# A change to a kernel

A Trainium2 kernel in Tile. Each change is traced through the code before it is run; then its result is given, and at the end why.

## The inputs

From the reference program:

~~~python
D_MODEL = 1024
BATCH = 1
SEQ = 2048
DEPTH = 1
DEC_BATCH = 8
DEC_SEQ = 8
PAST_LEN = 16384
PAGE_SIZE = 128
H_A = 8
DK_A = 128
DV_A = 128
QK_A = H_A * DK_A
D_A = H_A * DV_A
CHUNK = 64
D_B = 1024
CONV_W = 31
PLE_DIM = 256
EPS = 1e-6
SPLIT_SIZES = (QK_A, QK_A, D_A, D_A, D_B, D_B, D_B, D_MODEL, D_MODEL)
N_IN = sum(SPLIT_SIZES)
SPLIT_POINTS = tuple(int(v) for v in np.cumsum(SPLIT_SIZES)[:-1])
kernel_name = "hybrid_hgrn2_conformer_step"
_first_inputs = setup_inputs
_narrow_inputs = setup_inputs
~~~

The reference program's inputs, by name, type and shape:

~~~text
x_prompt: float32 [1, 2048, 1024]
x_sample: float32 [8, 8, 1024]
state_hgrn: float32 [1, 8, 8, 128, 128]
state_conv: float32 [1, 8, 30, 1024]
p_prompt: float32 [1, 1, 2048, 256]
p_sample: float32 [1, 8, 8, 256]
lb_param: float32 [1, 1024]
norm_mix: float32 [1, 1024]
w_in: float32 [1, 1024, 9216]
b_in: float32 [1, 9216]
gnorm_a: float32 [1, 1024]
w_br_a: float32 [1, 1024, 1024]
conv_w: float32 [1, 31, 1024]
conv_b: float32 [1, 1024]
ln_g: float32 [1, 1024]
ln_b: float32 [1, 1024]
w_br_b: float32 [1, 1024, 1024]
w_o: float32 [1, 1024, 1024]
w_ple: float32 [1, 256, 1024]
w_ple_gate: float32 [1, 1024, 1024]
norm_ple: float32 [1, 1024]
norm_final: float32 [1024]
~~~

## The kernel

This version passes the check below. Parts that the changes do not touch are left out, as marked.

~~~python
import bisect
from contextlib import ExitStack
import concourse.bass as bass
import concourse.tile as tile
from concourse import mybir
from concourse._compat import with_exitstack
from concourse.masks import make_identity
F32 = mybir.dt.float32
F32R = mybir.dt.float32r
I32 = mybir.dt.int32
AF = mybir.ActivationFunctionType
ALU = mybir.AluOpType
PSUM = bass.MemoryType.PSUM
DRAM = bass.MemoryType.DRAM
P = 128
KB = 8
D = 1024
NH = 8
SEQ = 2048
NS = 64
T = SEQ + NS
HALF = 1024
G = 512
CW = 31
# ... lines 25 to 30 stand in the diff
    return bass.AP(t.tensor, t.offset + off, [list(t.ap[0])] + [list(d) for d in dims])
def f32(ap):
    return ap.bitcast(F32)
@with_exitstack
def tile_hybrid_step(
    ctx: ExitStack,
    tc: tile.TileContext,
    x_prompt, x_sample, state_hgrn, state_conv, p_prompt, p_sample, lb_param, norm_mix,
    w_in, b_in, gnorm_a, w_br_a, conv_w, conv_b, ln_g, ln_b, w_br_b, w_o, w_ple,
    w_ple_gate, norm_ple, norm_final,
    y_p, y_s, nh_p, nc_p, nh_s, nc_s,
):
# ... lines 43 to 47 left out
    dram = ctx.enter_context(tc.tile_pool(name="dram", bufs=1, space=DRAM))
    g_dr = dram.tile([D, T], F32, name="g_dr")
    cv_dr = dram.tile([D, T], F32, name="cv_dr")
    zb_dr = dram.tile([D, T], F32, name="zb_dr")
    ma_dr = dram.tile([D, T], F32, name="ma_dr")
    am_dr = dram.tile([D, 2, T], F32, name="am_dr")
    mg_dr = dram.tile([2 * D, T], F32, name="mg_dr")
    const = ctx.enter_context(tc.tile_pool(name="const", bufs=1))
    xres = ctx.enter_context(tc.tile_pool(name="xres", bufs=1))
    st12 = ExitStack()
    wp = st12.enter_context(tc.tile_pool(name="wp", bufs=3, side="right"))
    stg = st12.enter_context(tc.tile_pool(name="stg", bufs=5, side="right"))
    ps_mm = st12.enter_context(tc.tile_pool(name="ps_mm", bufs=3, space=PSUM))
    st1 = ExitStack()
    c1 = st1.enter_context(tc.tile_pool(name="c1", bufs=1))
    h2 = st1.enter_context(tc.tile_pool(name="h2", bufs=2))
    h1 = st1.enter_context(tc.tile_pool(name="h1", bufs=1))
    xp = st1.enter_context(tc.tile_pool(name="xp", bufs=3))
    sm = st1.enter_context(tc.tile_pool(name="sm", bufs=4))
# ... lines 67 to 87 stand in the diff
    nc.vector.memset(epst, EPS)
    onest = const.tile([P, P], F32, name="onest")
    nc.vector.memset(onest, 1.0 / D)
    lbv = c1.tile([P, NH], F32, name="lbv")
    oml = c1.tile([P, NH], F32, name="oml")
    lbt = vcol[:, 72 + 8 * LBP:80 + 8 * LBP]
    lmx = c1.tile([P, NH], F32, name="lmx")
    nc.vector.tensor_copy(lmx, lbt)
    nc.vector.tensor_tensor(out=lbv, in0=lbt, in1=lmx, op=ALU.subtract)
    nc.scalar.activation(out=lbv, in_=lbv, func=AF.Exp)
    nc.vector.reciprocal(out=oml, in_=lbv)
    nc.vector.tensor_tensor(out=oml, in0=oml, in1=lbv, op=ALU.mult)
# ... lines 100 to 107 stand in the diff
        nc.tensor.transpose(tr[:, 32 * j:32 * j + CW], cw_r[:, P * j:P * (j + 1)], ident[0:CW, 0:CW])
    nc.vector.tensor_copy(cw[:, :, 0:CW], tr[:, 0:256].rearrange("p (j i) -> p j i", i=32)[:, :, 0:CW])
    dmask = c1.tile([P, 32], F32, name="dmask")
    nc.vector.tensor_reduce(
        out=dmask, in_=ident.rearrange("p (a t) -> p t a", t=32), axis=mybir.AxisListType.X, op=ALU.add)
    lmask = {}
    for h in (1, 2, 4, 8, 16):
        nb = 16 // h
        red = c1.tile([P, 16], F32, name="red", tag="red", bufs=2)
        nc.vector.tensor_reduce(
            out=red[:, 0:nb], in_=dmask.rearrange("p (b e i) -> p b e i", e=2, i=h)[:, :, 0, :],
            axis=mybir.AxisListType.X, op=ALU.add)
        m = c1.tile([P, 16], I32, name=f"lmask{h}")
        nc.vector.tensor_copy(
            m.rearrange("p (b i) -> p b i", i=h), red[:, 0:nb].unsqueeze(2).broadcast_to([P, nb, h]))
        lmask[h] = m
    smask = c1.tile([NS, 8], F32, name="smask")
    nc.vector.tensor_reduce(
        out=smask, in_=ident[0:NS, 0:NS].rearrange("p (b i) -> p b i", i=8), axis=mybir.AxisListType.X, op=ALU.add)
    lvl = [c1.tile([P, 2, 576], F32, name=f"lvl{i}") for i in range(3)]
    for t in lvl:
        nc.gpsimd.memset(t, 0.0)
    at = c1.tile([P, 4, P], F32, name="at")
    at_s = c1.tile([NS, NS], F32, name="at_s")
    qm = c1.tile([P, 8, NS], F32, name="qm")
    for t in (at, at_s, qm):
        nc.gpsimd.memset(t, 0.0)
    s_all = c1.tile([P, NH, P], F32, name="s_all")
    tails = c1.tile([P, NH, 30], F32, name="tails")
    nc.gpsimd.memset(tails, 0.0)
    d32p = ps_1.tile([P, 5, 96], F32, name="d32p")
    nc.vector.memset(d32p, 0.0)
    units = []
    clock = [0.0]
# ... lines 142 to 148 stand in the diff
    blocks = []
    class Block:
        def __init__(self, src):
            self.src = src
            self.i = len(blocks)
            self.raw = self.hi = self.lo = None
            blocks.append(self)
    def load_raw(b):
        b.raw = wp.tile([P, KB, P], F32, tag="raw", name="raw", bufs=2)
        nc.sync.dma_start(out=b.raw, in_=b.src.rearrange("(k p) c -> p k c", p=P))
    def split_w(b):
        b.hi = wp.tile([P, KB, P], F32R, tag="whi", name="whi")
        b.lo = wp.tile([P, KB, P], F32R, tag="wlo", name="wlo")
        nc.scalar.activation(out=b.hi, in_=b.raw, func=AF.Copy)
        nc.vector.tensor_tensor(out=b.lo, in0=b.raw, in1=f32(b.hi), op=ALU.subtract)
        b.raw = None
    X = {}
    def x_alloc(slot, cap=None):
        cap = cap or (512, 576)[slot]
        X[slot] = (xres.tile([P, KB, cap], F32R, tag=f"x{slot}h", name=f"x{slot}h"),
                   xres.tile([P, KB, cap], F32R, tag=f"x{slot}l", name=f"x{slot}l"))
    xt = {}
    def x_load(b):
        n = P if b < 16 else NS
        t = xp.tile([P, D], F32, tag="xt", name="xt", bufs=4)
        xt[b] = t
        src = x_prompt[0, b * P:(b + 1) * P, :] if b < 16 else x_s2
        nc.sync.dma_start(out=t[0:n], in_=src)
    def x_norm(b):
        n = P if b < 16 else NS
        t = xt[b]
        ss = sm.tile([P, 2], F32, tag="xss", name="xss")
        for e in range(2):
            junk = h1.tile([P, G], F32, tag="kt", name="junk")
            nc.scalar.activation(out=junk[0:n], in_=t[0:n, e * G:(e + 1) * G], func=AF.Square, accum_out=ss[0:n, e:e + 1])
        rs = sm.tile([P, 1], F32, tag="xrs", name="xrs")
# ... lines 185 to 215 stand in the diff
    def store(out, in_, lag=0):
        if lag:
            pend.append((now[0] + lag, out, in_))
        else:
            nc.scalar.dma_start(out=out, in_=in_)
    def flush(i):
        keep = [e for e in pend if e[0] > i]
# ... lines 223 to 226 left out
    def at_time(t, fn, prio=2):
        todo.append((t, prio, len(todo), fn))
    s_state = {}
    class Hgrn:
# ... lines 231 to 235 left out
        def alloc_kq(self):
            if self.kq is None:
                self.kq = h2.tile([P, 2, 576], F32, tag="kq", name="kq")
# ... lines 239 to 255 left out
            pt = ps_1.tile([P, G], F32, tag="tr", name="vtr")
# ... lines 257 to 261 left out
            pt = ps_1.tile([P, G], F32, tag="tr", name="vtr")
            nc.tensor.transpose(pt[0:NS, 0:P], self.vt[:, 512:576], ident)
            nc.scalar.activation(out=self.vs, in_=pt[0:NS, 0:P], func=AF.Copy)
            self.s0 = xp.tile([P, 8, P], F32, tag="xt", name="s0", bufs=4)
            nc.sync.dma_start(out=self.s0, in_=state_hgrn[0, :, self.j].rearrange("b k v -> k b v"))
            self.vm = xp.tile([NS, 8, P], F32, tag="xt", name="vm", bufs=4)
# ... lines 268 to 297 left out
        def mm_diag(self):
# ... lines 299 to 304 left out
        def mm_level(self, h):
            lv = lvl[h.bit_length() % 3]
            kk = self.kq if h == 1 else lv
            if h == 16:
                self.ab = ps_1.tile([P, 4, P], F32, tag="ab", name="ab")
            if h <= 16:
                dst, s = (self.ab, 0) if h == 16 else (d32p, 16 + 16 * h.bit_length())
                for c, nq in self.chunks(h):
                    for b in range(nq):
                        o = P * c + 32 * b
                        nc.tensor.matmul(
                            dst[32 * b:32 * b + 32, c, s:s + 16], lhsT=kk[:, 0, o:o + 32],
                            rhs=lv[:, 1, o:o + 32].rearrange("p (a e i) -> p a e i", e=2, i=h)[:, :, 1, :],
                            start=True, stop=True)
            else:
                for c in range(4):
                    for b in range(64 // h):
                        o = 2 * h * b
                        nc.tensor.matmul(
                            self.ab[o:o + h, c, o + h:o + 2 * h], lhsT=lv[:, 0, P * c + o:P * c + o + h],
                            rhs=lv[:, 1, P * c + o + h:P * c + o + 2 * h], start=True, stop=True)
# ... lines 326 to 331 left out
        def evac_level(self, h):
            m = 4 if h > 4 else self.m
            nb = 16 // h
            src = (view(self.ab, 0, [[P, 4], [16, 1], [1, 16]]) if h == 16 else
                   view(d32p, 16 + 16 * h.bit_length(), [[96, m], [h, nb], [1, h]]))
            nc.vector.copy_predicated(
                view(self.d32, h, [[32, m], [2 * h, nb], [1, h]]),
                view(lmask[h], 0, [[0, m], [h, nb], [1, h]]),
                src)
# ... lines 341 to 362 left out
            pt = ps_1.tile([P, G], F32, tag="tr", name="ktr")
# ... lines 364 to 366 left out
        def k_turn_sample(self):
            self.kts = h1.tile([NS, P], F32, tag="kts", name="kts")
            pt = ps_1.tile([P, G], F32, tag="tr", name="ktr")
            nc.tensor.transpose(pt[0:NS, 0:P], self.kq[:, 0, 512:576], ident)
            nc.scalar.activation(out=self.kts, in_=pt[0:NS, 0:P], func=AF.Copy)
        def mm_kv(self):
            self.kv = ps_1.tile([P, 4, P], F32, tag="kv", name="kv")
            for c in range(4):
                nc.tensor.matmul(self.kv[:, c, :], lhsT=self.kt[:, c, :], rhs=self.v[:, c, :], start=True, stop=True)
        def chain(self):
            j = self.j
            prev = s_state.get(j)
            st = h2.tile([P, 4, P], F32, tag="st", name="st")
# ... lines 380 to 395 left out
        def mm_o(self):
            self.o = ps_1.tile([P, 4, P], F32, tag="o", name="o")
            for c in range(4):
                last = self.s[c] is None
# ... lines 400 to 403 left out
        def norm(self, o, n, m):
            ss = sm.tile([P, 4], F32, tag="oss", name="oss")
            on = h1.tile([P, 4, P], F32, tag="on", name="on")
            for c in range(m):
                nc.scalar.activation(out=on[0:n, c, :], in_=o[0:n, c, :], func=AF.Square, accum_out=ss[0:n, c:c + 1])
            rs = sm.tile([P, 4], F32, tag="ors", name="ors")
# ... lines 410 to 420 left out
            pt = ps_1.tile([P, G], F32, tag="tr", name="otr")
            for c in range(4):
                nc.tensor.transpose(pt[:, P * c:P * (c + 1)], self.on[:, c, :], ident)
            g = stg.tile([P, 576], F32, tag="st", name="gst")
# ... lines 425 to 436 left out
        def sample_state(self, e):
            kv = ps_1.tile([P, 4, P], F32, tag="kv", name="kvs")
# ... lines 439 to 442 left out
            nc.vector.tensor_tensor(out=s0, in0=s0, in1=kv, op=ALU.add)
            if e:
                store(nh_s[0, :, self.j].rearrange("b k v -> k b v"), self.s0, 1)
        def sample_norm(self):
            self.ons = self.norm(self.os, NS, 1)
        def sample_turn(self):
            j = self.j
            pt = ps_1.tile([P, G], F32, tag="tr", name="otr")
            nc.tensor.transpose(pt[:, 0:NS], self.ons[0:NS, 0, :], ident[0:NS, 0:NS])
            g = stg.tile([P, 576], F32, tag="st", name="gst")
            nc.vector.scalar_tensor_tensor(
                out=g[:, 0:NS], in0=pt[:, 0:NS], scalar=vc(GNA, j), in1=self.za[:, 512:576], op0=ALU.mult, op1=ALU.mult)
            store(g_dr[P * j:P * (j + 1), SEQ:T], g[:, 0:NS], 1)
        def plan(self, t0, tv):
            smp = self.smp
            ev = []
            def put(t, *fns):
# ... lines 460 to 473 stand in the diff
            put(8.2, self.chain)
            put(9.0, self.mm_o)
# ... lines 476 to 482 stand in the diff
                put(8.0, self.sample_decay)
                put(9.2, lambda: self.sample_state(0))
                put(9.9, lambda: self.sample_state(1))
            at_time(tv, self.v_turn)
            if self.smp:
                at_time(tv + 1.0, self.v_turn_sample)
    u_prev = {}
    class Conv:
# ... lines 491 to 493 left out
        def evac_gb(self, ps, n):
            self.sg = h1.tile([P, G], F32, tag="sg", name="sg")
            nc.scalar.activation(out=self.sg[:, 0:n], in_=ps[:, 0:n], func=AF.Sigmoid, bias=bias("gb", self.j))
        def evac_ga(self, ps, o, n):
            j = self.j
            if self.u is None:
                self.u = h2.tile([P, 30 + G], F32, tag="u", name="u")
                prev = u_prev.get(j)
                prev = tails[:, j, :] if prev is None else prev
                nc.scalar.activation(out=self.u[:, 0:30], in_=prev, func=AF.Copy)
                if self.smp:
                    self.us = h1.tile([P, 8, 38], F32, tag="us", name="us")
# ... lines 506 to 514 left out
            if n > a:
                nc.vector.scalar_tensor_tensor(
                    out=self.us[:, :, 30:38], in0=ps[:, a:n].rearrange("p (b i) -> p b i", i=8), scalar=bias("ga", j),
                    in1=self.sg[:, a:n].rearrange("p (b i) -> p b i", i=8), op0=ALU.add, op1=ALU.mult)
        def taps(self, i0, i1):
            j = self.j
            if i0 == 0:
                self.acc = h2.tile([P, G], F32, tag="acc", name="acc")
            for i in range(i0, i1):
                w = cw[:, j, i:i + 1]
                if i == 0:
                    nc.vector.tensor_scalar(
                        out=self.acc, in0=self.u[:, 0:G], scalar1=w, scalar2=vc(CB, j), op0=ALU.mult, op1=ALU.add)
                else:
                    nc.vector.scalar_tensor_tensor(
                        out=self.acc, in0=self.u[:, i:i + G], scalar=w, in1=self.acc, op0=ALU.mult, op1=ALU.add)
            if i1 == CW:
                store(cv_dr[P * j:P * (j + 1), self.tok0:self.tok0 + G], self.acc, 1)
        def state_load(self):
# ... lines 534 to 573 stand in the diff
                self.accs = h1.tile([P, 8, 8], F32, tag="accs", name="accs")
            for i in range(i0, i1):
                w = cw[:, j, i:i + 1]
                if i == 0:
                    nc.vector.tensor_scalar(
                        out=self.accs, in0=self.us[:, :, 0:8], scalar1=w, scalar2=vc(CB, j), op0=ALU.mult, op1=ALU.add)
                else:
                    nc.vector.scalar_tensor_tensor(
                        out=self.accs, in0=self.us[:, :, i:i + 8], scalar=w, in1=self.accs, op0=ALU.mult, op1=ALU.add)
            if i1 == CW:
# ... lines 584 to 593 stand in the diff
        step = 0.05
        n = int((t1 - t0) / step)
        ws = [weight(t0 + step * i) for i in range(n)]
        total = sum(ws)
        jobs = [(c, i) for c in convs for i in range(CW)]
        acc, k = 0.0, 0
        for i in range(n):
            acc += ws[i]
            while k < len(jobs) and acc >= total * (k + 0.5) / len(jobs):
                c, tap = jobs[k]
                at_time(t0 + step * i, lambda c=c, tap=tap: c.taps(tap, tap + 1))
                k += 1
        for c, tap in jobs[k:]:
            at_time(t1, lambda c=c, tap=tap: c.taps(tap, tap + 1))
    def spill(dr, j, func, kind, ps, t0, n):
        s = stg.tile([P, 576], F32, tag="st", name="sp")
        nc.scalar.activation(out=s[:, 0:n], in_=ps[:, 0:n], func=func, bias=bias(kind, j))
        store(dr[P * j:P * (j + 1), t0:t0 + n], s[:, 0:n])
# ... lines 612 to 615 left out
    def plan_head(hf, j):
        base = clock[-1]
        parts = halves[hf]
        bl = {}
        for kind in ("f", "q", "v", "za", "zb", "gb", "ga", "ma", "mb"):
            c0 = UNIT_OF[kind] * D + P * j
            bl[kind] = Block(w_in[0][:, c0:c0 + P])
        hg = [Hgrn(j, hf * HALF + G * s, hf == 1 and s == 1) for s in range(2)]
        cv = [Conv(j, hf * HALF + G * s, hf == 1 and s == 1) for s in range(2)]
        def add(kind, part):
            s, t0, c0, n = part
            evac = {
                "f": lambda ps: hg[s].evac_f(ps, c0, n),
                "q": lambda ps: hg[s].evac_q(ps, c0, n),
                "v": lambda ps: hg[s].evac_v(ps, c0, n),
                "za": lambda ps: hg[s].evac_za(ps, c0, n),
                "zb": lambda ps: spill(zb_dr, j, AF.Silu, "zb", ps, t0, n),
                "ma": lambda ps: spill(ma_dr, j, AF.Sigmoid, "ma", ps, t0, n),
                "mb": lambda ps: spill(am_dr[:, 0], j, AF.Sigmoid, "mb", ps, t0, n),
                "gb": lambda ps: cv[s].evac_gb(ps, n),
                "ga": lambda ps: cv[s].evac_ga(ps, c0, n),
            }[kind]
            Unit(n, bl[kind], s, c0, evac)
        if j == 0:
            seq = [(kind, parts[0]) for kind in ("f", "q", "v")] + [
                (kind, p) for kind in ("f", "q", "v") for p in parts[1:]]
        else:
            seq = [(kind, p) for kind in ("f", "q", "v") for p in parts]
        t_q, t_v, t_u = {}, {}, {}
        for kind, part in seq:
            add(kind, part)
            {"q": t_q, "v": t_v, "f": {}}[kind][part[0]] = clock[-1]
        for kind in ("za", "zb"):
            for part in parts:
                add(kind, part)
        for part in parts:
# ... lines 652 to 660 stand in the diff
        length = end - base
        if (hf, j) == (1, NH - 1):
            plan_taps(cv, t_u[0] + 0.1, t_u[0] + 11.0, lambda t: 1.0)
        else:
            plan_taps(cv, t_u[0] + 0.1, t_u[0] + length - 0.1,
                      lambda t: 1.0 if t < b or a + length < t < b + length else TAP_RATIO)
        if hf == 1:
            cv[1].plan_state(t_u[1] + 0.1)
    for hf in range(2):
        for j in range(NH):
            plan_head(hf, j)
    class GLoad:
        def __init__(self, slot, t0, n):
# ... lines 674 to 689 stand in the diff
    def evac_a(dm, t0, n):
        rows = slice(P * dm, P * (dm + 1))
        box = {}
        def pre():
            box["m"] = stg.tile([P, 576], F32, tag="st", name="mal")
            nc.sync.dma_start(out=box["m"][:, 0:n], in_=ma_dr[rows, t0:t0 + n])
        def evac(ps):
            s = box["m"][:, 0:n]
            nc.vector.tensor_tensor(out=s, in0=ps[:, 0:n], in1=s, op=ALU.mult)
            store(am_dr[rows, 1, t0:t0 + n], s, 1)
        return pre, evac
    def evac_b(dm, t0, n):
        rows = slice(P * dm, P * (dm + 1))
        box = {}
        def pre():
            box["m"] = p2["io"].tile([P, 2, G], F32, tag="gate", name="gate", bufs=GATE_BUFS)
            nc.sync.dma_start(out=box["m"][:, :, 0:n], in_=am_dr[rows, :, t0:t0 + n])
        def evac(ps):
            m, a = box["m"][:, 0, 0:n], box["m"][:, 1, 0:n]
            nc.vector.tensor_tensor(out=m, in0=ps[:, 0:n], in1=m, op=ALU.mult)
            nc.vector.tensor_tensor(out=a, in0=m, in1=a, op=ALU.add)
# ... lines 711 to 717 stand in the diff
    first = {}
    for which, w, times, ev in (("a", w_br_a, t_a, evac_a), ("b", w_br_b, t_b, evac_b)):
        for hf in range(2):
# ... lines 721 to 732 stand in the diff
        flush(10 ** 6)
        st1.close()
        st2 = ExitStack()
        p2["st"] = st2
        p2["sb"] = st2.enter_context(tc.tile_pool(name="p2", bufs=1, reuse_waits="tile"))
        p2["io"] = st12.enter_context(tc.tile_pool(name="p2r", bufs=1, side="right", reuse_waits="tile"))
        p2["ps"] = st2.enter_context(tc.tile_pool(name="p2ps", bufs=1, space=PSUM, reuse_waits="tile"))
    def cv_slot(wide):
        return ("cvw", [P, KB, 320], 2) if wide else ("cv", [P, KB, 256], 4)
    class LnGroup:
        def __init__(self, slot, t0, n):
            self.slot, self.t0, self.n = slot, t0, n
        def load(self):
            n, t0 = self.n, self.t0
            tag, shape, bufs = cv_slot(t0 in (256, 1280, 1792))
            self.cv = p2["sb"].tile(shape, F32, tag=tag, name="cv", bufs=bufs)
            nc.sync.dma_start(out=self.cv[:, :, 0:n], in_=cv_dr[:, t0:t0 + n].rearrange("(k p) t -> p k t", p=P))
# ... lines 750 to 759 left out
        def center(self):
            n = self.n
            self.sum = p2["sb"].tile([P, 320], F32, tag="sum", name="sum", bufs=2)
            for k in range(KB):
# ... lines 764 to 767 left out
                else:
                    sq = p2["sb"].tile([P, 320], F32, tag="sq", name="sq", bufs=2)
                    nc.scalar.activation(out=sq[:, 0:n], in_=c, func=AF.Square)
                    nc.gpsimd.tensor_tensor(out=self.sum[:, 0:n], in0=self.sum[:, 0:n], in1=sq[:, 0:n], op=ALU.add)
# ... lines 772 to 775 left out
        def rstd(self):
            n = self.n
            self.rs = p2["sb"].tile([P, 320], F32, tag="rs", name="rs", bufs=2)
            nc.scalar.activation(out=self.rs[:, 0:n], in_=self.vr[:, 0:n], func=AF.Sqrt, bias=epst)
            nc.vector.reciprocal(out=self.rs[:, 0:n], in_=self.rs[:, 0:n])
        def load_z(self):
            n, t0 = self.n, self.t0
            self.z = p2["sb"].tile([P, KB, 320], F32, tag="zb", name="zb")
            nc.sync.dma_start(out=self.z[:, :, 0:n], in_=zb_dr[:, t0:t0 + n].rearrange("(k p) t -> p k t", p=P))
        def scale(self):
            n = self.n
            for k in range(KB):
                c = self.cv[:, k, 0:n]
# ... lines 789 to 845 stand in the diff
    for k in (0, 2):
        at_time(te - 3, lambda k=k: ga[0].load(xp, "xt", [P, D], 4, k, k + 2, 0, G), 3)
# ... lines 848 to 861 stand in the diff
        nc.sync.dma_start(out=r, in_=src[P * k:P * (k + 1), G * e:G * (e + 1)])
        late["r", e, k] = r
    def big_split(hi, lo, k, e):
        r = late["r", e, k]
        nc.scalar.activation(out=hi[:, k, 0:G], in_=r, func=AF.Copy)
        nc.vector.tensor_tensor(out=lo[:, k, 0:G], in0=r, in1=f32(hi[:, k, 0:G]), op=ALU.subtract)
    def open_p3():
        flush(10 ** 6)
        p2["st"].close()
        pool = ctx.enter_context(tc.tile_pool(name="p3w", bufs=1, reuse_waits="tile"))
        late["wo"] = [(pool.tile([P, KB, G], F32R, name=f"woh{e}"), pool.tile([P, KB, G], F32R, name=f"wol{e}"))
# ... lines 873 to 878 left out
    class Out:
# ... lines 880 to 889 left out
        def load(self):
            b, n = self.b, self.n
            if b:
                self.load_m()
            self.h = p3.tile([P, D], F32, tag="h", name="h", bufs=3)
            nc.sync.dma_start(out=self.h[0:n], in_=x_prompt[0, b * P:(b + 1) * P, :] if b < 16 else x_s2)
# ... lines 896 to 909 left out
        def out_proj(self):
# ... lines 911 to 915 left out
            rs = rstd(self.h, n)
# ... lines 917 to 928 left out
        def turn(self):
# ... lines 930 to 943 left out
        def gate(self):
            n, b = self.n, self.b
            for e in range(2):
                pp = self.gemm(self.ph, self.pl, (wph, wpl), e, 2, slice(G * e, G * (e + 1)))
                pg = self.gemm(self.th, self.tl, wg[e], e, KB)
                g = p3.tile([P, G], F32, tag="g", name="g")
                nc.scalar.activation(out=g[0:n], in_=pg[0:n], func=AF.Sigmoid)
                nc.vector.tensor_tensor(out=g[0:n], in0=pp[0:n], in1=g[0:n], op=ALU.mult)
                h = self.h[0:n, e * G:(e + 1) * G]
                nc.vector.tensor_tensor(out=h, in0=g[0:n], in1=h, op=ALU.add)
            rs = rstd(self.h, n)
            nc.vector.scalar_tensor_tensor(
                out=self.h[0:n], in0=self.h[0:n], scalar=rs[0:n], in1=nfin[0:n], op0=ALU.mult, op1=ALU.mult)
            nc.scalar.dma_start(out=y_p[0, b * P:(b + 1) * P, :] if b < 16 else y_s2, in_=self.h[0:n])
    outs = [Out(b) for b in range(17)]
    lns = [LnGroup(s, t0, n) for s, t0, n in (
        (0, 0, 256), (0, 256, 256), (1, 512, 256), (1, 768, 256),
        (0, 1024, 256), (0, 1280, 256), (1, 1536, 256), (1, 1792, 320))]
    at_time(t_a[0] + 6.5, open_p2, 4)
    def ln_plan(g, t0):
        for dt, fn in ((0, g.load), (2, g.mean), (4, g.mean_mm), (5, g.center), (8, g.var_mm), (9, g.rstd),
                       (9.1, g.load_z), (10.5, g.scale)):
            at_time(t0 + dt, fn)
# ... lines 967 to 987 stand in the diff
        slots.setdefault(i, []).append((prio, t, n, fn))
    uses = {}
# ... lines 990 to 996 stand in the diff
        if b + 2 < len(blocks):
            slots.setdefault(i + RAW_LAG, []).append((4, 0.5, b, lambda b=b: load_raw(blocks[b + 2])))
    for i, u in enumerate(units):
        now[0] = i
        for fn in u.pre:
            fn()
        for v in units[i:i + 3]:
            if v.loads:
                v.loads()
                v.loads = None
        ps = ps_mm.tile([P, G], F32, tag="mm", name="mm")
# ... lines 1008 to 1013 stand in the diff
                    start=(k == 0 and w is u.block.hi and x is xh), stop=(k == KB - 1 and w is u.block.lo))
        for _, _, _, fn in sorted(slots.get(i, []), key=lambda e: e[:3]):
            fn()
        for fn in u.post:
            fn()
        u.evac(ps)
        flush(i)
# ... lines 1021 to 1024 left out
    p3 = ctx.enter_context(tc.tile_pool(name="p3", bufs=2, reuse_waits="tile"))
    nfin = p3.tile([P, D], F32, name="nfin", bufs=1)
    wph = p3.tile([P, 2, D], F32R, name="wph", bufs=1)
    wpl = p3.tile([P, 2, D], F32R, name="wpl", bufs=1)
# ... lines 1029 to 1044 left out
    def rstd(t, n):
# ... lines 1046 to 1049 left out
        rs = p3.tile([P, 1], F32, tag="rs3", name="rs3", bufs=4)
# ... lines 1051 to 1075 left out
def kernel(**inputs):
# ... lines 1077 to 1083 left out
    for name in _INS:
        a = _np.ascontiguousarray(inputs[name])
        arrays[f"in_{name}_dram"] = a
        args.append(nc.dram_tensor(f"in_{name}_dram", a.shape, _mybir.dt.from_np(a.dtype), kind="ExternalInput").ap())
    for i, (shape, dtype) in enumerate(_OUTS):
        dt = _mybir.dt.from_np(_np.dtype(dtype))
        args.append(nc.dram_tensor(f"out_{i}_dram", shape, dt, kind="ExternalOutput").ap())
# ... lines 1091 to 1094 left out
~~~

## The check

Each version is built for the chip and then run in the instruction-level simulator with its race detector on. The run must end, and the outputs must be finite and agree with the reference within bounds. A version can fail by a data race, a semaphore race, a deadlock, NaN or inf, wrong values, a read of memory that it has not written, or a refusal by the build. The simulator fills memory that was never written with NaN and refuses most reads of bytes that still belong to an earlier tile. Tile gives a tile its slot at its first write; tiles of one tag take their slots in the order in which the code first writes them, while other ready work may be reordered; a deadlock over slots is found when the kernel is built.

## Change 1, to the kernel above

~~~diff
--- before.py
+++ after.py
@@ -25,6 +25,17 @@
 EPS = 1e-6
 TAP_RATIO = 2.2
 RAW_LAG = 1
+KTS = 6.9
+SIN = 0.6
+MMD = 1.25
+START = [(0, 1, "norm", 4), (0, 3, "norm", 5), (0, 5, "turn", 4), (1, 1, "norm", 6), (1, 2, "turn", 5),
+         (1, 4, "norm", 7), (1, 5, "turn", 6), (2, 1, "turn", 7)]
+BOUNDARY = [(-4, 1, "norm", 8), (-4, 5, "norm", 9), (-3, 1, "norm", 10), (-3, 5, "norm", 11),
+            (-2, 1, "turn", 8), (-2, 3, "load", 12), (-2, 5, "turn", 9), (-2, 7, "load", 13),
+            (-1, 1, "turn", 10), (-1, 3, "load", 14), (-1, 5, "turn", 11), (-1, 7, "load", 15), (-1, 7, "norm", 12),
+            (0, 1, "norm", 13), (0, 3, "turn", 12), (0, 5, "load", 16), (0, 6, "norm", 14),
+            (1, 0, "turn", 13), (1, 3, "norm", 15), (1, 5, "turn", 14), (2, 0, "turn", 15), (2, 3, "norm", 16),
+            (2, 6, "turn", 16)]
 GATE_BUFS = 3
 UNIT_OF = {"q": 0, "f": 1, "v": 2, "za": 3, "ga": 4, "gb": 5, "zb": 6, "ma": 7, "mb": 8}
 def view(t, off, dims):
@@ -67,21 +78,25 @@
     ps_1 = st1.enter_context(tc.tile_pool(name="ps_1", bufs=1, space=PSUM))
     ident = const.tile([P, P], F32, name="ident")
     make_identity(nc, ident)
-    vrow = xp.tile([P, P], F32, tag="xt", name="vrow", bufs=4)
-    nc.sync.dma_start(out=vrow[0:72], in_=b_in[0].rearrange("(r c) -> r c", c=P))
-    for i, vec in enumerate((norm_mix, gnorm_a, conv_b, ln_g, ln_b, norm_ple, lb_param)):
-        nc.sync.dma_start(out=vrow[72 + 8 * i:80 + 8 * i], in_=vec[0].rearrange("(r c) -> r c", c=P))
+    nmix = c1.tile([P, D], F32, name="nmix")
+    nc.scalar.dma_start(out=nmix, in_=norm_mix[0].rearrange("(a d) -> a d", a=1).broadcast_to([P, D]))
+    vrow = h1.tile([P, P], F32, tag="sg", name="vrow")
+    nc.scalar.dma_start(out=vrow[0:72], in_=b_in[0].rearrange("(r c) -> r c", c=P))
+    for i, vec in enumerate((gnorm_a, conv_b, ln_g, ln_b, norm_ple, lb_param)):
+        nc.scalar.dma_start(out=vrow[72 + 8 * i:80 + 8 * i], in_=vec[0].rearrange("(r c) -> r c", c=P))
+    cw_r = view(h2.tile([P, 2, 576], F32, tag="kq", name="cw_r"), 0, [[1, D]])[0:CW]
+    nc.scalar.dma_start(out=cw_r, in_=conv_w[0])
     vcol = const.tile([P, P], F32, name="vcol")
     tr = ps_1.tile([P, G], F32, tag="tr", name="tr")
-    nc.tensor.transpose(tr[:, 0:P], vrow, ident)
-    nc.vector.tensor_copy(vcol, tr[:, 0:P])
+    nc.tensor.transpose(tr[:, 0:120], vrow[0:120], ident[0:120, 0:120])
+    nc.vector.tensor_copy(vcol[:, 0:120], tr[:, 0:120])
     def bias(kind, j):
         c = UNIT_OF[kind] * 8 + j
         return vcol[:, c:c + 1]
     def vc(i, j):
         c = 72 + 8 * i + j
         return vcol[:, c:c + 1]
-    NMIX, GNA, CB, LNG, LNB, NPLE, LBP = range(7)
+    GNA, CB, LNG, LNB, NPLE, LBP = range(6)
     mhalf = const.tile([P, 1], F32, name="mhalf")
     nc.vector.memset(mhalf, -0.5)
     epst = const.tile([P, 1], F32, name="epst")
@@ -100,8 +115,6 @@
     nc.vector.tensor_copy(lmx, oml)
     nc.vector.tensor_tensor(out=lbv, in0=oml, in1=lmx, op=ALU.subtract)
     nc.vector.tensor_scalar(out=oml, in0=lbv, scalar1=-1.0, scalar2=1.0, op0=ALU.mult, op1=ALU.add)
-    cw_r = xp.tile([CW, D], F32, tag="xt", name="cw_r", bufs=4)
-    nc.sync.dma_start(out=cw_r, in_=conv_w[0])
     cw = c1.tile([P, KB, 32], F32, name="cw")
     tr = ps_1.tile([P, G], F32, tag="tr", name="tr")
     for j in range(KB):
@@ -142,7 +155,7 @@
     class Unit:
         def __init__(self, n, block, xs, c0, evac, extra=0.0):
             self.n, self.block, self.xs, self.c0, self.evac = n, block, xs, c0, evac
-            self.pre, self.post, self.loads = [], [], None
+            self.pre, self.mid, self.post, self.loads = [], {}, [], None
             self.i = len(units)
             units.append(self)
             clock.append(clock[-1] + n / 512.0 + extra)
@@ -185,31 +198,28 @@
         nc.gpsimd.tensor_tensor(out=rs[0:n], in0=ss[0:n, 0:1], in1=ss[0:n, 1:2], op=ALU.add)
         nc.gpsimd.tensor_scalar(out=rs[0:n], in0=rs[0:n], scalar1=1.0 / D, scalar2=EPS, op0=ALU.mult, op1=ALU.add)
         nc.gpsimd.tensor_tensor(out=rs[0:n], in0=rs[0:n], in1=mhalf[0:n], op=ALU.pow)
-        nc.vector.tensor_scalar(out=t[0:n], in0=t[0:n], scalar1=rs[0:n], scalar2=None, op0=ALU.mult)
-    def x_transpose(slot, bs, pool_tags):
-        xh, xl = X[slot]
-        bs4 = [b for b in bs if b < 16]
+        nc.vector.scalar_tensor_tensor(
+            out=t[0:n], in0=t[0:n], scalar=rs[0:n], in1=nmix[0:n], op0=ALU.mult, op1=ALU.mult)
+    turns = [0]
+    def x_turn(b, e, tags):
+        xh, xl = X[b // 4 % 2]
+        pt = ps_1.tile([P, 4, P], F32, tag=tags[turns[0] % len(tags)], name="xtr")
+        turns[0] += 1
+        for i in range(4):
+            k = 4 * e + i
+            nc.tensor.transpose(pt[:, i, :], xt[b][:, P * k:P * (k + 1)], ident)
+        c = slice(P * (b % 4), P * (b % 4 + 1))
+        h, l = xh[:, 4 * e:4 * e + 4, c], xl[:, 4 * e:4 * e + 4, c]
+        nc.scalar.activation(out=h, in_=pt, func=AF.Copy)
+        nc.vector.tensor_tensor(out=l, in0=pt, in1=f32(h), op=ALU.subtract)
+    def x_turn_sample(tag):
+        xh, xl = X[1]
+        pt = ps_1.tile([P, KB, NS], F32, tag=tag, name="xtr")
         for k in range(KB):
-            pool, tag = pool_tags[k % len(pool_tags)]
-            pt = pool.tile([P, G], F32, tag=tag, name="xtr")
-            n = P * len(bs4)
-            for i, b in enumerate(bs4):
-                nc.tensor.transpose(pt[:, P * i:P * (i + 1)], xt[b][:, P * k:P * (k + 1)], ident)
-            nc.scalar.activation(out=xh[:, k, 0:n], in_=pt[:, 0:n], func=AF.Copy, scale=vc(NMIX, k))
-            nc.vector.scalar_tensor_tensor(
-                out=xl[:, k, 0:n], in0=pt[:, 0:n], scalar=vc(NMIX, k), in1=f32(xh[:, k, 0:n]),
-                op0=ALU.mult, op1=ALU.subtract)
-    def x_transpose_sample(slot, pool_tags):
-        xh, xl = X[slot]
-        pool, tag = pool_tags[0]
-        pt = pool.tile([P, G], F32, tag=tag, name="xtr")
-        for k in range(KB):
-            nc.tensor.transpose(pt[:, NS * k:NS * (k + 1)], xt[16][0:NS, P * k:P * (k + 1)], ident[0:NS, 0:NS])
-        for k in range(KB):
-            nc.scalar.activation(out=xh[:, k, 512:576], in_=pt[:, NS * k:NS * (k + 1)], func=AF.Copy, scale=vc(NMIX, k))
-            nc.vector.scalar_tensor_tensor(
-                out=xl[:, k, 512:576], in0=pt[:, NS * k:NS * (k + 1)], scalar=vc(NMIX, k),
-                in1=f32(xh[:, k, 512:576]), op0=ALU.mult, op1=ALU.subtract)
+            nc.tensor.transpose(pt[:, k, :], xt[16][0:NS, P * k:P * (k + 1)], ident[0:NS, 0:NS])
+        h, l = xh[:, :, 512:576], xl[:, :, 512:576]
+        nc.scalar.activation(out=h, in_=pt, func=AF.Copy)
+        nc.vector.tensor_tensor(out=l, in0=pt, in1=f32(h), op=ALU.subtract)
     todo = []
     pend = []
     now = [0]
@@ -460,14 +470,14 @@
                 for fn in fns:
                     at_time(t0 + t, fn, 0)
             put(0.0, self.prep)
-            put(1.0, self.mm_diag)
+            put(MMD, self.mm_diag)
             for i, h in enumerate((1, 2, 4, 8, 16, 32, 64)):
                 put(0.75 * i, lambda h=h: self.decay(h), lambda h=h: self.grow(h))
-                put(0.75 * i + 1.0, lambda h=h: self.mm_level(h))
+                put(0.75 * i + MMD, lambda h=h: self.mm_level(h))
             put(3.2, self.evac_diag, lambda: self.evac_level(1), lambda: self.evac_level(2))
             put(4.5, lambda: self.evac_level(4), lambda: self.evac_level(8))
             put(5.25, self.final)
-            put(5.4, lambda: self.evac_level(16))
+            put(4.6 + MMD, lambda: self.evac_level(16))
             put(6.25, self.k_turn)
             put(6.6, self.gather)
             put(7.25, self.mm_kv)
@@ -476,7 +486,7 @@
             put(9.9, self.norm_o)
             put(11.2, self.turn_o)
             if smp:
-                put(6.3, self.k_turn_sample)
+                put(KTS, self.k_turn_sample)
                 put(7.5, self.sample_o)
                 put(8.3, self.sample_norm)
                 put(9.5, self.sample_turn)
@@ -534,40 +544,33 @@
             j = self.j
             self.sc = []
             for e in range(2):
-                r = sm.tile([120, P], F32, tag="scr", name="scr", bufs=2)
+                r = stg.tile([P, 576], F32, tag="st", name="scr")[0:120, 0:P]
                 nc.sync.dma_start(
                     out=r, in_=state_conv[0, 4 * e:4 * e + 4, :, P * j:P * (j + 1)].rearrange("b r c -> (b r) c"))
                 self.sc.append(r)
         def state_in(self):
-            j = self.j
+            pt = ps_1.tile([P, G], F32, tag="tr", name="sctr")
             for e in range(2):
-                r = self.sc[e]
-                pt = ps_1.tile([P, G], F32, tag="tr", name="sctr")
-                nc.tensor.transpose(pt[:, 0:120], r, ident[0:120, 0:120])
-                nc.scalar.activation(
-                    out=self.us[:, 4 * e:4 * e + 4, 0:30], in_=pt[:, 0:120].rearrange("p (b r) -> p b r", r=30), func=AF.Copy)
+                nc.tensor.transpose(pt[:, 120 * e:120 * (e + 1)], self.sc[e], ident[0:120, 0:120])
+            nc.scalar.activation(
+                out=self.us[:, :, 0:30], in_=pt[:, 0:240].rearrange("p (b r) -> p b r", r=30), func=AF.Copy)
         def state_copy(self):
-            self.so = []
-            for e in range(2):
-                c = sm.tile([P, 120], F32, tag="sco", name="sco", bufs=2)
-                nc.scalar.activation(
-                    out=c.rearrange("p (b r) -> p b r", r=30), in_=self.us[:, 4 * e:4 * e + 4, 8:38], func=AF.Copy)
-                self.so.append(c)
+            self.so = stg.tile([P, 576], F32, tag="st", name="sco")[:, 0:240].rearrange("p (e r) -> p e r", e=2)
+            nc.scalar.activation(
+                out=self.so.rearrange("p e (b r) -> p (e b) r", r=30), in_=self.us[:, :, 8:38], func=AF.Copy)
         def state_out(self):
             j = self.j
+            pt = ps_1.tile([P, G], F32, tag="tr", name="sctr")
             for e in range(2):
-                pt = ps_1.tile([P, G], F32, tag="tr", name="sctr")
-                nc.tensor.transpose(pt[0:120, 0:P], self.so[e], ident)
-                r = sm.tile([120, P], F32, tag="scr", name="scr", bufs=2)
-                nc.scalar.activation(out=r, in_=pt[0:120, 0:P], func=AF.Copy)
-                store(nc_s[0, 4 * e:4 * e + 4, :, P * j:P * (j + 1)].rearrange("b r c -> (b r) c"), r)
-        def tail_out(self):
-            j = self.j
-            pt = ps_1.tile([P, G], F32, tag="tr", name="sctr")
-            nc.tensor.transpose(pt[0:30, 0:P], self.u[:, G:G + 30], ident)
-            r = sm.tile([120, P], F32, tag="scr", name="scr", bufs=2)
-            nc.scalar.activation(out=r[0:30], in_=pt[0:30, 0:P], func=AF.Copy)
-            store(nc_p[0, 0, :, P * j:P * (j + 1)], r[0:30])
+                nc.tensor.transpose(pt[0:120, P * e:P * (e + 1)], self.so[:, e, :], ident)
+            nc.tensor.transpose(pt[0:30, 2 * P:3 * P], self.u[:, G:G + 30], ident)
+            r = stg.tile([P, 576], F32, tag="st", name="sct")[0:120]
+            nc.scalar.activation(out=r[:, 0:2 * P], in_=pt[0:120, 0:2 * P], func=AF.Copy)
+            nc.scalar.activation(out=r[0:30, 2 * P:3 * P], in_=pt[0:30, 2 * P:3 * P], func=AF.Copy)
+            for e in range(2):
+                store(nc_s[0, 4 * e:4 * e + 4, :, P * j:P * (j + 1)].rearrange("b r c -> (b r) c"),
+                      r[:, P * e:P * (e + 1)], e)
+            store(nc_p[0, 0, :, P * j:P * (j + 1)], r[0:30, 2 * P:3 * P], 2)
         def sample_taps(self, i0, i1):
             j = self.j
             if i0 == 0:
@@ -584,10 +587,9 @@
                 store(cv_dr[P * j:P * (j + 1), SEQ:T], self.accs.rearrange("p b i -> p (b i)"), 1)
         def plan_state(self, t0):
             at_time(t0 - 1.5, self.state_load)
-            at_time(t0, self.state_in)
-            at_time(t0 + 1, self.state_copy)
-            at_time(t0 + 2, self.state_out)
-            at_time(t0 + 3, self.tail_out)
+            at_time(t0 + SIN, self.state_in)
+            at_time(t0 + SIN + 1, self.state_copy)
+            at_time(t0 + SIN + 2, self.state_out)
             for i in range(4):
                 at_time(t0 + 2 + i, lambda a=8 * i, b=min(8 * i + 8, CW): self.sample_taps(a, b))
     def plan_taps(convs, t0, t1, weight):
@@ -652,9 +654,12 @@
             add("gb", part)
             add("ga", part)
             t_u[part[0]] = clock[-1]
-        for kind in ("ma", "mb"):
-            for part in parts:
-                add(kind, part)
+        if j == NH - 1:
+            seq = [(kind, p) for p in parts for kind in ("ma", "mb")]
+        else:
+            seq = [(kind, p) for kind in ("ma", "mb") for p in parts]
+        for kind, part in seq:
+            add(kind, part)
         hg[0].plan(t_q[0] + 0.1, t_v[0] + 0.1)
         hg[1].plan(max(t_q[0] + 6.2, t_q[1] + 0.1), t_v[1] + 0.1)
         a, b, end = t_q[0], t_q[0] + 11.5, clock[-1]
@@ -674,16 +679,16 @@
             self.slot, self.t0, self.n = slot, t0, n
             self.parts = []
         def load(self, pool, tag, shape, bufs, k0, k1, o, n):
-            t = pool.tile(shape, F32, tag=tag, name="gl", bufs=bufs)
+            self.load_to(pool.tile(shape, F32, tag=tag, name="gl", bufs=bufs), shape, k0, k1, o, n)
+        def load_to(self, t, shape, k0, k1, o, n):
             v = view(t, 0, [[shape[-1] if len(shape) == 3 else n, k1 - k0], [1, n]])
             t0 = self.t0 + o
             nc.sync.dma_start(out=v, in_=g_dr[P * k0:P * k1, t0:t0 + n].rearrange("(k p) t -> p k t", p=P))
             self.parts.append((v, k0, k1, o, n))
-        def split(self):
-            x_alloc(self.slot)
+        def split(self, k):
             xh, xl = X[self.slot]
             for v, k0, k1, o, n in self.parts:
-                for k in range(k0, k1):
+                if k0 <= k < k1:
                     nc.scalar.activation(out=xh[:, k, o:o + n], in_=v[:, k - k0, :], func=AF.Copy)
                     nc.vector.tensor_tensor(
                         out=xl[:, k, o:o + n], in0=v[:, k - k0, :], in1=f32(xh[:, k, o:o + n]), op=ALU.subtract)
@@ -711,7 +716,7 @@
             t = p2["io"].tile([P, 2, G], F32R, tag="mg", name="mg", bufs=2)
             nc.scalar.activation(out=t[:, 0, 0:n], in_=a, func=AF.Copy)
             nc.vector.tensor_tensor(out=t[:, 1, 0:n], in0=a, in1=f32(t[:, 0, 0:n]), op=ALU.subtract)
-            store(mg_dr.rearrange("(h r) t -> r h t", h=2)[rows, :, t0:t0 + n], f32(t[:, :, 0:n]), 1)
+            nc.sync.dma_start(out=mg_dr.rearrange("(h r) t -> r h t", h=2)[rows, :, t0:t0 + n], in_=f32(t[:, :, 0:n]))
         return pre, evac
     t_a = [None, None]
     t_b = [None, None]
@@ -721,12 +726,14 @@
             parts = halves[hf]
             times[hf] = clock[-1]
             first[which, hf] = len(units)
-            for dm in range(KB):
-                b = Block(w[0][:, P * dm:P * (dm + 1)])
-                for s, t0, c0, n in parts:
-                    pre, e = ev(dm, t0, n)
-                    u = Unit(n, b, s, c0, e)
-                    u.loads = pre
+            for dms in ((0, 1), (2,), (3,), (4,), (5,), (6, 7)):
+                bs = [Block(w[0][:, P * dm:P * (dm + 1)]) for dm in dms]
+                for s in range(2):
+                    for dm, b in zip(dms, bs):
+                        for _, t0, c0, n in (p for p in parts if p[0] == s):
+                            pre, e = ev(dm, t0, n)
+                            u = Unit(n, b, s, c0, e)
+                            u.loads = pre
     t_end = clock[-1]
     p2 = {}
     def open_p2():
@@ -789,57 +796,48 @@
                 nc.vector.tensor_tensor(out=c, in0=c, in1=self.rs[:, 0:n], op=ALU.mult)
                 nc.scalar.activation(out=c, in_=c, func=AF.Silu, scale=vc(LNG, k), bias=vc(LNB, k))
                 nc.gpsimd.tensor_tensor(out=c, in0=c, in1=self.z[:, k, 0:n], op=ALU.mult)
-        def split(self):
+        def split(self, k):
             n = self.n
             xh, xl = X[self.slot]
             o = self.t0 - (0, 512, 1024, 1536)[min(self.t0 // 512, 3)]
-            for k in range(KB):
-                c = self.cv[:, k, 0:n]
-                nc.scalar.activation(out=xh[:, k, o:o + n], in_=c, func=AF.Copy)
-                nc.vector.tensor_tensor(out=xl[:, k, o:o + n], in0=c, in1=f32(xh[:, k, o:o + n]), op=ALU.subtract)
-    for b in (0, 1, 2, 3):
+            c = self.cv[:, k, 0:n]
+            nc.scalar.activation(out=xh[:, k, o:o + n], in_=c, func=AF.Copy)
+            nc.vector.tensor_tensor(out=xl[:, k, o:o + n], in0=c, in1=f32(xh[:, k, o:o + n]), op=ALU.subtract)
+    for b in (0, 1):
         x_load(b)
     load_raw(blocks[0])
+    for b in (2, 3):
+        x_load(b)
     load_raw(blocks[1])
     x_alloc(0)
     x_alloc(1)
-    mmt = [(ps_mm, "mm")]
-    for b in (0, 1, 2, 3):
+    def x_steps(steps, tags):
+        for i, at, op, b in steps:
+            u = units[i]
+            if op == "load":
+                u.mid.setdefault(at, []).append(lambda b=b: x_load(b))
+            elif op == "norm":
+                u.mid.setdefault(at, []).append(lambda b=b: x_norm(b))
+            elif b == 16:
+                u.mid.setdefault(at, []).append(lambda: x_turn_sample(tags[0]))
+            else:
+                u.mid.setdefault(at, []).append(lambda b=b: x_turn(b, 0, tags))
+                u.mid.setdefault(at + 2, []).append(lambda b=b: x_turn(b, 1, tags))
+    every = ("tr", "ab", "kv", "o")
+    for b in range(4):
         x_norm(b)
+        for e in range(2):
+            x_turn(b, e, every)
+        x_load(4 + b)
     split_w(blocks[0])
     load_raw(blocks[2])
-    x_transpose(0, [0, 1, 2, 3], mmt)
-    for b in (4, 5, 6, 7):
-        x_load(b)
-    def norms(bs):
-        def go():
-            for b in bs:
-                x_norm(b)
-        return go
-    units[0].pre.append(norms((4, 5, 6, 7)))
-    units[1].post.append(lambda: x_transpose(1, [4, 5, 6, 7], mmt))
-    h1_first = next(u.i for u in units if u.block.i == 9 * NH)
-    def h1_pre():
-        for b in (8, 9, 10, 11):
-            x_load(b)
-    def h1_c():
-        x_alloc(0)
-        x_transpose(0, [8, 9, 10, 11], mmt)
-        for b in (12, 13, 14, 15):
-            x_load(b)
-    def h1_d():
-        x_alloc(1)
-        x_transpose(1, [12, 13, 14, 15], mmt)
-        x_load(16)
-    def h1_s():
-        x_norm(16)
-        x_transpose_sample(1, mmt)
-    units[h1_first - 7].pre.append(h1_pre)
-    units[h1_first - 4].pre.append(norms((8, 9, 10, 11)))
-    units[h1_first - 2].post.insert(0, h1_c)
-    units[h1_first].pre.append(norms((12, 13, 14, 15)))
-    units[h1_first + 1].post.insert(0, h1_d)
-    units[h1_first + 3].post.insert(0, h1_s)
+    x_steps(START, every)
+    i0 = next(u.i for u in units if u.block.i == 9 * NH)
+    for b in (8, 9, 10, 11):
+        units[i0 - 7].pre.append(lambda b=b: x_load(b))
+    units[i0 - 2].pre.append(lambda: x_alloc(0))
+    units[i0].pre.append(lambda: x_alloc(1))
+    x_steps([(i0 + i, at, op, b) for i, at, op, b in BOUNDARY], ("tr",))
     fa0, fa1, fb0, fb1 = (first[k] for k in (("a", 0), ("a", 1), ("b", 0), ("b", 1)))
     ga = [GLoad(0, 0, 512), GLoad(1, 512, 512), GLoad(0, 1024, 512), GLoad(1, 1536, 576)]
     te = t_a[0]
@@ -848,14 +846,23 @@
     for tag, k in (("kq", 0), ("rp", 2)):
         at_time(te - 3, lambda tag=tag, k=k: ga[1].load(h2, tag, [P, 2, 576], 2, k, k + 2, 0, G), 3)
         at_time(te - 0.5, lambda tag=tag, k=k: ga[1].load(h2, tag, [P, 2, 576], 2, k + 4, k + 6, 0, G), 3)
-    for k in range(4, KB):
-        at_time(te - 3.1, lambda k=k: ga[0].load(stg, "st", [P, 576], 5, k, k + 1, 0, G), 3)
+    for i in range(2):
+        at_time(te - 3, lambda i=i: ga[0].load_to(lvl[i], [P, 2, 576], 4 + 2 * i, 6 + 2 * i, 0, G), 3)
     for i, (g, o, n) in enumerate(((2, 0, 256), (2, 256, 256), (3, 0, 256), (3, 256, 320))):
         at_time(te + 7.5 + i, lambda g=g, o=o, n=n: ga[g].load(p2["sb"], *cv_slot(g == 3 and o > 0), 0, KB, o, n), 3)
-    units[fa0 - 3].post.append(ga[0].split)
-    units[fa0 - 1].post.append(ga[1].split)
-    units[fa1 - 2].post.append(ga[2].split)
-    units[fa1 - 1].post.append(ga[3].split)
+    def fill(slot, first_use, parts):
+        last = max(u.i for u in units[:first_use] if u.xs == slot)
+        us = units[last + 1:first_use]
+        pieces = [(p, k) for p in parts for k in range(KB)]
+        us[0].post.append(lambda: x_alloc(slot))
+        for i, (p, k) in enumerate(pieces):
+            us[i * len(us) // len(pieces)].post.append(lambda p=p, k=k: p.split(k))
+    def next_use(slot, i):
+        return next(u.i for u in units[i:] if u.xs == slot)
+    fill(0, next_use(0, fa0), [ga[0]])
+    fill(1, next_use(1, fa0), [ga[1]])
+    fill(0, next_use(0, fa1), [ga[2]])
+    fill(1, next_use(1, fa1), [ga[3]])
     late = {}
     def big_load(src, k, e):
         r = stg.tile([P, 576], F32, tag="st", name="bwr")[:, 0:G]
@@ -967,21 +974,15 @@
     for i in range(4):
         ln_plan(lns[i], t_a[0] + (8.1, 9.8, 16.8, 18.5)[i])
         ln_plan(lns[4 + i], (t_a[0] + (20.2, 21.9)[i]) if i < 2 else (t_b[0] + (0.3, 2.0)[i - 2]))
-    def fill(slot, a, b):
-        def go():
-            x_alloc(slot)
-            a.split()
-            b.split()
-        return go
     at_time(t_b[1] + 0.5, open_p3, 3)
     for i in range(2 * KB):
         at_time(t_b[1] + 1.1 + 0.7 * i, lambda e=i // KB, k=i % KB: load_wo(e, k), 3)
         at_time(t_b[1] + 2.4 + 0.7 * i, lambda e=i // KB, k=i % KB: split_wo(e, k), 1.5)
     at_time(t_b[1] + 13, lambda: outs[0].load_m(), 3)
-    units[fb0 - 3].post.append(fill(0, lns[0], lns[1]))
-    units[fb0 - 1].post.append(fill(1, lns[2], lns[3]))
-    units[fb1 - 2].post.append(fill(0, lns[4], lns[5]))
-    units[fb1 - 1].post.append(fill(1, lns[6], lns[7]))
+    fill(0, next_use(0, fb0), lns[0:2])
+    fill(1, next_use(1, fb0), lns[2:4])
+    fill(0, next_use(0, fb1), lns[4:6])
+    fill(1, next_use(1, fb1), lns[6:8])
     slots = {}
     for t, prio, n, fn in todo:
         i = min(bisect.bisect_right(clock, t + 1e-6) - 1, len(units) - 1)
@@ -990,7 +991,7 @@
     for u in units:
         uses.setdefault(u.block.i, []).append(u.i)
     for b in range(1, len(blocks)):
-        i = uses[b - 1][0]
+        i = max(uses[b][0] - 3, 0)
         if b >= 3:
             i = max(i, uses[b - 3][-1])
         slots.setdefault(i, []).append((1, 0.0, b, lambda b=b: split_w(blocks[b])))
@@ -1008,6 +1009,8 @@
         xh, xl = X[u.xs]
         sl = slice(u.c0, u.c0 + u.n)
         for k in range(KB):
+            for fn in u.mid.get(k, []):
+                fn()
             for w, x in ((u.block.hi, xh), (u.block.hi, xl), (u.block.lo, xh)):
                 nc.tensor.matmul(
                     ps[:, 0:u.n], lhsT=w[:, k, :], rhs=x[:, k, sl],
~~~

### Trace

1. Hunks, in order.
- Constants KTS, SIN, MMD, START, BOUNDARY.
- New c1 tile `nmix`. `vrow` moves to h1 tag "sg" and `cw_r` to h2 tag "kq"; 120 rows are transposed.
- Unit gains `mid`. `x_norm` multiplies by `nmix`. `x_turn` and `x_turn_sample` use ps_1 tags.
- Hgrn times shift. Conv state tiles move from sm to stg "st". `state_in` and `state_out` are merged.
- ma/mb order changes for the last head. GLoad and LnGroup split by k. `mg_dr` is stored at once on sync.
- Stage a/b blocks are grouped, the start and boundary are rescheduled, `fill` is rewritten, and `split_w` runs 3 units ahead.

2. Constants. Six vectors end at row 72+48=120, and `vrow[0:120]` is exactly what the transpose reads. `vcol[:, 120:128]` stays unwritten. The highest index is LBP=5, columns 112:120. `cw_r` needs 1024 of the 1152 elements in "kq", rows 0:31, all loaded before the `cw` transposes. Closed.

3. Space: `nmix` adds 4096 B. The sm tags give back 2x512 + 2x480 = 1984 B. Growth is about 2 KiB; the total cannot be formed from the printed lines.

4. PSUM. Tags tr, ab, kv, o and `d32p` (480 fp32 = 1920 B) take five banks and "mm" three: eight. `x_turn` fills 4x128 fp32 and `x_turn_sample` 8x64, each 2 KiB. Can a transpose in the middle of a unit's accumulation clear its bits? The Trainium skill's PSUM page limits the clearing to the bank written, and `ps` is another bank. Closed.

5. Start order. Does unit 3, the first with slot 1, find X[1] full? Norms 4, 5 run in unit 0 at k=1, 3; turn 4 at k=5, 7; turn 5 in unit 1 at k=2, 4; norm 6 at 1, turn 6 at 5, 7; norm 7 at 4; turn 7 in unit 2 at 1, 3. Each norm precedes its turn, and all precede unit 3. `x_load(4 + b)` follows both turns of b, so four "xt" slots suffice.

6. Boundary. The last head of half 0 now runs slot 0, 0, 1, 1, so `units[i0 - 2].pre` may replace X[0]. Turns 8 to 11 fill it in i0-2 and i0-1. `load 12` is appended to mid[3] after turn 8's second half; 13, 14, 15, 16 likewise follow 9, 10, 11, 12. X[1] is replaced at i0. Turn 15 ends at (2, 2), norm 16 is at (2, 3), turn 16 at (2, 6). Unit i0+3 is the first to read slot 1. `junk` shares tag "kt": hg[1] starts at base+9.2, `k_turn` falls in relative unit 15 and `mm_kv` in unit 16 = i0-2, and no norm stands between. Closed.

7. `split_w` against `load_raw`. Raw b is loaded at slot i(b-2)+1 with prio 4, while the split has prio 1, so i(b) must be greater than i(b-2)+1 once past the preloaded raws.
- Blocks 1, 2: i=0, raws preloaded. Block 3: i=3, raw at 1. Block 4: 5, raw at 1. Block 5: 7 against 4. Block 6: 8 against 6. Block 7: 11 against 8.
- Boundary, relative to the head: ma 11, mb 12, f 15 (raw 12), q 16 (raw 13), v 17 (raw 16). The tightest is v: 17 > 16.
- Stage a, numbering its first unit 45: A0 42, A1 43 (raw 38), A2 46 (raw 43), A3 48 (raw 44), A4 50 (raw 47), A6 54, A7 55 (raw 53), next half 58, 59. First uses are 45, 46, 49, 51, 53, 57, 58, 61, 62.
Each split comes before its use and not before the last use of block b-3. Closed.

8. Hgrn. With MMD 1.25, `mm_level(h)` runs at 0.75i+1.25. If level buffers rotate by three, the soonest rewrite is 0.75i+1.5 or later. Evacuation of levels 1, 2 at 3.2 follows 2.0; of 4, 8 at 4.5 follows 3.5; of 16 at 5.85 follows 4.25. `mm_level(64)` now precedes evacuation of 16; it writes rows 0:64, columns 64:128, while the evacuation reads columns 0:16, so values stay. KTS moves the `kq` read past `gather`, whose body is left out.

9. `ga[0].load_to(lvl[i], ...)` at te-3. Is lvl still read? With head length 9x2.125=19.125, hg[1] starts at base+9.325; `mm_level(64)` is at base+15.075 = te-4.05, gather at te-3.2. The load has prio 3, after them. It covers columns 0:512 of 576 only, so sample columns survive. `sample_decay` and `chain` bodies are left out.

10. `fill`. ga[0]: last slot 0 unit is fa0-5, where te-3 falls (te-3.25 to te-2.25). Splits sit in four units fa0-4..fa0-1, two k each. ga[1]: the second load at te-0.5 falls in fa0-1; splits in fa0, fa0+1, and slot 1 is first read at fa0+2. ga[2] splits in fa1-2, fa1-1; ga[3] in fa1, fa1+1, loaded by te+10.5. `open_p2` at te+6.5 comes after the ga[0] and ga[1] splits, so closing st1 loses nothing.

11. Do later splits starve the "cv" slots? ln6 at t_b0+0.3 takes ln0's slot, split in fb0-4 and fb0-3. Wide slots: ln1, ga3, then ln5 and ln7 likewise. No split waits on a load that waits on it.

12. Conv state. `us` columns 30:38 are written by `evac_ga`, which ends at t_u; `state_in` at t_u+0.7 writes 0:30, copy at +1.7, `sample_taps(0, 8)` at +2.1. 240 columns split 8x30; (e b) merges, since 4x30=120. `state_out` writes rows 0:120 and 0:30, and stores only those.

13. "st" has five slots. Could "tr" and "st" wait in a circle? Two scr tiles live until t_u+0.7 and sco until t_u+2.7 = te-1.55, before the first `mal` load in fa0-2. Other holders are spills or g tiles whose stores need neither tag. In fa0+1, four `mal` tiles plus one g take all five slots. No cycle found.

14. `mg_dr` is written on sync from a tile finished by vector. Tile orders the write and the later `load_m` through the DRAM tile. A delayed SP queue costs only time. `am_dr[rows, 1]` for fb0 was stored in half 0 of stage a, and `am_dr[:, 0]` by the `mb` spills of the heads before it.

15. Weighing. No fault was found. The riskiest new access is the `lvl` load, closed by `mm_level(64)` at te-4.05 and by columns 0:512 of 576. Remaining doubt lies in unseen bodies, the space total and slot deadlock. The forecast is that the check passes.

Verdict before the run: it passes the check (chance of passing: 82 in 100).

### Result

The version passed the check.

## Why change 1 passed

A near version deadlocked:

~~~text
DeadlockException: Deadlock detected!
Tile xt_8459 (needed by I-8460, InstDMACopy from kernel.py::189) is waiting for a slot of tag 'xt' (without tag= or offset=, a tile's tag is its name) of pool 'xp' (bufs=4); all of that tag's slots are held by xt_7998, xt_8000, xt_8383, xt_8411.
Tile xtr_8452 (needed by I-8453, InstMatmult from kernel.py::210) is waiting for a slot of tag 'kv' of pool 'ps_1' (bufs=1); all of that tag's slots are held by kv_8416.
If the tiles on a line above must be live at the same time, raise bufs= for their tag or give some of them another tag.
  line 1093, in kernel: with _tile.TileContext(nc) as tc:
~~~

From that version to this one:

~~~diff
--- before.py
+++ after.py
@@ -680,5 +680,6 @@
             self.parts = []
         def load(self, pool, tag, shape, bufs, k0, k1, o, n):
-            t = pool.tile(shape, F32, tag=tag, name="gl", bufs=bufs)
+            self.load_to(pool.tile(shape, F32, tag=tag, name="gl", bufs=bufs), shape, k0, k1, o, n)
+        def load_to(self, t, shape, k0, k1, o, n):
             v = view(t, 0, [[shape[-1] if len(shape) == 3 else n, k1 - k0], [1, n]])
             t0 = self.t0 + o
@@ -837,5 +838,5 @@
     units[i0 - 2].pre.append(lambda: x_alloc(0))
     units[i0].pre.append(lambda: x_alloc(1))
-    x_steps([(i0 + i, at, op, b) for i, at, op, b in BOUNDARY], ("tr", "kv"))
+    x_steps([(i0 + i, at, op, b) for i, at, op, b in BOUNDARY], ("tr",))
     fa0, fa1, fb0, fb1 = (first[k] for k in (("a", 0), ("a", 1), ("b", 0), ("b", 1)))
     ga = [GLoad(0, 0, 512), GLoad(1, 512, 512), GLoad(0, 1024, 512), GLoad(1, 1536, 576)]
@@ -846,6 +847,6 @@
         at_time(te - 3, lambda tag=tag, k=k: ga[1].load(h2, tag, [P, 2, 576], 2, k, k + 2, 0, G), 3)
         at_time(te - 0.5, lambda tag=tag, k=k: ga[1].load(h2, tag, [P, 2, 576], 2, k + 4, k + 6, 0, G), 3)
-    for k in range(4, KB):
-        at_time(te - 3.1, lambda k=k: ga[0].load(stg, "st", [P, 576], 5, k, k + 1, 0, G), 3)
+    for i in range(2):
+        at_time(te - 3, lambda i=i: ga[0].load_to(lvl[i], [P, 2, 576], 4 + 2 * i, 6 + 2 * i, 0, G), 3)
     for i, (g, o, n) in enumerate(((2, 0, 256), (2, 256, 256), (3, 0, 256), (3, 256, 320))):
         at_time(te + 7.5 + i, lambda g=g, o=o, n=n: ga[g].load(p2["sb"], *cv_slot(g == 3 and o > 0), 0, KB, o, n), 3)
~~~

The fragile place is the tag list of the boundary turns. The last head of half 0 starts its second `Hgrn` at base+9.2, so `mm_kv` lands at 16.45, after the matmuls of unit i0-2. `chain`, its reader by plan, lands at 17.4, after those of unit i0-1. Turn 10 runs between them, at k=1 and k=3 of unit i0-1.

With `("tr", "kv")` the second half of each boundary turn took "kv", as 16 turns precede the boundary. The message fits: `xtr_8452` waits for `kv_8416`. `xt_8459`, likely the load of 14 at k=3, waits behind `xt_7998` and `xt_8000` (likely 10 and 11), `xt_8383` and `xt_8411` (12 and 13). Block 10 keeps its slot until that second half is done. The exact edge that keeps `chain` from running is not shown.

`x_steps([...], ("tr",))` removes this. In `x_turn` the two reads of a "tr" tile directly follow its transposes, so none stays open across a unit. At the start, `every` may include "kv" because no planned `Hgrn` step has run by then: the first plan starts at 2.1, after the matmuls of unit 2, and turn 7 ends at k=3 of that unit. Two of the rules at work, first writes of one tag in code order and a slot kept until its readers finish, come from the stated check and the message; the edge that keeps `chain` from running is not among them. The `lvl` change is not named by the message.

On a chip. No chip run of this version is shown, and a pass in the simulator leaves that open.

The trace in hindsight. The forecast was right. Steps 6 and 13 came nearest to deciding it. Step 6 placed `mm_kv` in i0-2 and checked the "kt" tag between, but did not ask which PSUM tags the boundary turns take while `kv` is open. Step 13 asked about a circle of "tr" and "st", not about "kv". Recounted: `mm_level(64)` te-4.05, gather te-3.2, the last `sco` use te-1.55, and the raw and split units all hold. One sentence of step 13 is false: "Other holders are spills or g tiles" leaves out the `sct` tile of `state_out`, which also takes "st". It is written at te-1.55, and its last store has lag 2, so it is still held when the first `mal` loads are issued; the pass shows that five slots were enough. The pass settles the doubts left on space, slot deadlock, `gather` against KTS, and the `lvl` load against `sample_decay` and `chain`; steps 3, 8 and 9 rested there on left-out lines.

To carry over. When transposes are moved into the middle of other units and borrow a one-slot PSUM tag, list for each borrowed tag the writer and last reader of its regular tile, and check that no borrowed use falls between them in code order.
